# Modulated transformer block: attention and convolution mixer, gated feed-forward

A Trainium2 kernel in Tile, and a series of changes to it. Each change is traced through the code, then its result is given.

The kernel streams its weight matrices through numbered slots: each slot's weights are loaded into a `raw` tile, split into `hi` and `lo` F32R halves two slots ahead, and multiplied by TensorE in the slot's `go`. Per slot, the main loop runs the registered tasks (evacuations, convolutions, norms, gate sums) before those matmuls, ordered by class. The up-projection keeps four `zp` banks open per group, and between its slots the half slots of the down-projection accumulate into three ("A") or four ("B") `u` banks, out of eight PSUM banks in all. The residual rows `x1` are spilled to `out` and loaded back by `unspill` for the last phase, which starts at slot `LAST0`. Tile makes the semaphores, and slots of a tag are given in the order of first writes.

## The inputs

The reference program's inputs, by name, type and shape:

~~~text
x: float32 [1, 256, 2048]
c: float32 [1, 2048]
w_ada: float32 [1, 2048, 12288]
b_ada: float32 [1, 12288]
norm1_g: float32 [1, 2048]
w_in: float32 [1, 2048, 6144]
q_norm_g: float32 [1, 128]
k_norm_g: float32 [1, 128]
conv_w: float32 [1, 3, 1024]
conv_b: float32 [1, 1024]
attn_out_g: float32 [1, 1024]
conv_out_g: float32 [1, 1024]
w_out: float32 [1, 2048, 2048]
norm2_g: float32 [1, 2048]
w_ffn_up: float32 [1, 2048, 11264]
ffn_conv_w: float32 [1, 3, 11264]
ffn_conv_b: float32 [1, 11264]
w_ffn_down: float32 [1, 5632, 2048]
~~~

## The kernel

This version passes the check below. Parts that the changes do not touch are left out, as marked.

~~~python
from contextlib import ExitStack
import concourse.bass as bass
import concourse.tile as tile
from concourse import mybir
from concourse.masks import make_identity
from concourse._compat import with_exitstack
F32 = mybir.dt.float32
F32R = mybir.dt.float32r
AF = mybir.ActivationFunctionType
ALU = mybir.AluOpType
AX = mybir.AxisListType
P = 128
D = 2048
S = 256
NK = D // P
ATT = 1024
HD = 128
NH = 8
DFF = 5632
EPS = 1e-6
SCALE = HD ** -0.5
NEG = -1e30
SH1, SC1, G1, SH2, SC2, G2 = range(6)
CFG = {'plan': [['a', 0, 6], ['b', 0, 6],
          ['x', [6, 7, 8, 9, 10, 11, 12, 13, 14, 15, 16, 17, 18, 19, 20, 21],
           [[0, 1, 2, 3], [4, 5, 6, 7], [8, 9, 10, 11]], [[0, 'A'], [1, 'A'], [0, 'B'], [1, 'B']],
           [[1, 2, 3], [1, 2, 3], [1, 2, 3], [1, 2, 3], [1, 2, 3], [1, 2, 3], [1, 2, 3], [1, 2, 3], [1, 2, 3],
            [1, 2, 3], [1, 2, 3], [1, 2, 3], [1, 2, 3], [1, 2, 3], [1, 2, 3], [1, 2, 3]]]],
 'last': 12,
 'gate_rows': [24, 28, 32, 36, 40, 44, 48, 52, 56, 60, 64, 68, 72, 76, 80, 84],
 'unit_act': [0, 1, 2, 3, 4, 5, 6, 7],
 'join': [[-8, -6], [4, 6]],
 'ada': [[0, 2, 256, False, 0, 5], [2, 0, 2048, False, 26, 22], [5, 0, 2048, False, 40, 32],
         [0, 8, 512, True, 11, 12], [3, 8, 512, False, 55, 7], [4, 0, 1024, False, 23, 22], [0, 4, 512, True, 4, 6],
         [0, 12, 512, False, 17, 4], [1, 4, 512, False, 3, 7], [4, 12, 512, False, 67, 8], [1, 8, 1024, False, 9, 8],
         [1, 2, 256, True, 1, 2], [4, 8, 512, False, 64, 8], [3, 0, 1024, False, 46, 10]],
 'bufs': [42, 6, 6, 3, 3],
 'turns': [['c', 0, 2], ['v', 0, 2], ['g', 0, 2], ['x', 0, 2], ['q', 0, 2], ['q', 2, 4], ['c', 2, 4], ['k', 0, 4],
           ['g', 2, 4], ['x', 2, 4], ['x', 4, 8], ['v', 2, 4], ['g1', 4, 8], ['k1', 4, 8], ['v0', 4, 8], ['c', 4, 8],
           ['g0', 4, 8], ['v1', 4, 8], ['q1', 4, 8], ['q0', 4, 16], ['k0', 4, 8], ['k0', 8, 16], ['v0', 8, 16],
           ['q1', 8, 12], ['q1', 12, 16], ['k1', 8, 16], ['v1', 8, 16], ['c0', 8, 16], ['x0', 8, 16], ['g0', 8, 16],
           ['x1', 8, 16], ['c1', 8, 16], ['g1', 8, 16]],
 'fill': [[3, 12]],
 'fill_at': [0, 14, 11],
 'tr3': 0,
 'keep': {},
 'taps': [1, 0, 22],
 'sslag': 1,
 'split': 8,
 'heads': [2, 8, 8, 4, 5, 5, 4, 4],
 'head_steps': [1, 1, 2, 3, 5],
 'conv': [[1, 3, 3, 3, 5, 8, 8, 8], [1, 2, 3, 2, 2, 3, 5, 5]],
 'qk': [[3, 5], [3, 7]],
 'norms': [52, 55],
 'x1': 47,
 'fcols': 14,
 'vload': 17,
 'slag': [[1, 3], [8, 12]],
 'hold': [1, 1, 0],
 'evac': [1, 1, 1],
 'sq': [5, 8, 2],
 'tr': [4, 7, 3],
 'part': 2,
 'up': [0, 1, 3],
 'gate': [7, 8, 14, 15],
 'cls': {'add': 2,
         'h2_rest': 1,
         'att_n': 1,
         'qk_norm': 0,
         'out_norm': 0,
         'cols': -1,
         'conv_q': 0,
         'att_q': -1,
         'up_gate': 2,
         'hold_a': 2,
         'spread': 1,
# ... lines 77 to 96 left out
         'conv_c': -1,
         'evac_in': 0,
         'qk_root': 0,
         'evac_out': -1,
         'bias': -1,
         'add_bias': -1,
         'up_silu': 2,
         'ss_cols': -1,
         'sum_rows': 1,
         'evac_sum': -1,
         'join_load': 1,
         'join_sum': 2},
 'up0': [[1, 2, 4], [0, 3, 4], [0, 2, 2], [0, 1, 3], [2, 2, 4], [2, 4, 6]],
 'la': 2,
 'near': 3,
 'h2_wide': 12,
 'direct': 4,
 'spill': [8, 3],
 'back': [2, 3, 8, 9],
 'x_first': [1, 2, 3, 4, 6, 8, 9, 10, 11, 12, 13, 14, 18, 20, 21, 22, 26, 27, 30, 31, 34, 37, 42, 43, 44, 45, 47, 48,
             49, 50, 51, 53, 56, 60, 61, 62, 65, 66, 67, 69, 74, 80, 82],
 'h_act': True,
 'h_lag': 0,
 'hi_late': [1, 2, 3, 9, 11, 12, 17, 18, 19, 20, 22, 23, 28, 30, 31, 39, 42, 44, 45, 47, 49, 51, 53, 54, 56, 57, 59,
             61, 65, 66, 70, 71, 72, 76, 77, 78, 79, 80, 82, 83],
 'first_hi': True,
 'cut': [4, 4, 4, 4, 4],
 'fold': 3,
 'twos': [],
 'part_lead': [4, 3, 2],
 'far': None,
 'sums_lead': 2,
 'sums_after': True}
@with_exitstack
def tile_block(
    ctx: ExitStack,
    tc: tile.TileContext,
    x, c, w_ada, b_ada, norm1_g, w_in, q_norm_g, k_norm_g, conv_w, conv_b,
    attn_out_g, conv_out_g, w_out, norm2_g, w_up, fcw, fcb, w_down, out,
):
    nc = tc.nc
    mm = nc.tensor.matmul
    act = nc.scalar.activation
    V = nc.vector
    const = ctx.enter_context(tc.tile_pool(name="const", bufs=1))
    sb = ctx.enter_context(tc.tile_pool(name="sb", bufs=1))
    ps = ctx.enter_context(tc.tile_pool(name="ps", bufs=1, space=bass.MemoryType.PSUM))
    ctx.enter_context(tc.manual_schedule())
    def bank(name):
        return ps.tile([P, 512], F32, tag="b", bufs=8, name=name)
    N_T2K, N_T1K, N_RAW, N_HL, N_T4K = CFG["bufs"]
    def t2k(name, dt=F32):
        return sb.tile([P, 512], dt, tag="t2k", bufs=N_T2K, name=name)
    def t1k(name, dt=F32):
        return sb.tile([P, 256], dt, tag="t1k", bufs=N_T1K, name=name)
    def small(n, name):
        return sb.tile([P, n], F32, tag="small", bufs=16, name=name, padded_shape=[P, 32])
    def t4k(name, dt=F32):
        return sb.tile([P, 1024], dt, tag="t4k", bufs=N_T4K, name=name)
    def rows(t, srcs, queue):
        at = 0
        for src, r in srcs:
            queue.dma_start(t[at:at + r, :], src)
            at += r
    def by_p(v):
        return v.rearrange("(r p) -> r p", p=P)
# ... lines 163 to 166 left out
    ident = const.tile([P, P], F32, name="ident")
    make_identity(nc, ident)
    ones = const.tile([P, P], F32, name="ones")
    nc.vector.memset(ones, 1.0)
    onesr = const.tile([P, P], F32R, name="onesr")
    V.tensor_copy(onesr, ones)
    mask = const.tile([P, P], F32, name="mask")
# ... lines 174 to 176 left out
    maskb, identb = (const.tile([P, P], mybir.dt.bfloat16, name=n) for n in ("maskb", "identb"))
# ... lines 178 to 180 left out
    def to_cols(v, n, name):
        p = bank("pv_" + name)
        nc.tensor.transpose(p[:, :n], v[:n, :], ident[:n, :n])
        t = const.tile([P, n], F32, name=name)
        act(t, p[:, :n], AF.Copy)
        return t
    def rsqrt_a(ss, n, scale):
        m, t = small(n, "rsm"), small(n, "rst")
        V.tensor_scalar(m, ss, scale, EPS, op0=ALU.mult, op1=ALU.add)
        act(t, m, AF.Sqrt)
        return m, t
    def rsqrt_b(r, m, t):
        V.reciprocal(out=r, in_=t)
        V.scalar_tensor_tensor(out=t, in0=r, scalar=-0.5, in1=r, op0=ALU.mult, op1=ALU.mult)
        V.tensor_tensor(out=t, in0=t, in1=m, op=ALU.mult)
        V.scalar_tensor_tensor(out=r, in0=t, scalar=1.5, in1=r, op0=ALU.add, op1=ALU.mult)
    def rsqrt(r, ss, n, scale):
        rsqrt_b(r, *rsqrt_a(ss, n, scale))
    pending, ready = [], []
    def want(issue, key=None):
        pending.append((issue, key))
    def load_next():
        if not pending:
            return
        issue, key = pending.pop(0)
# ... lines 206 to 208 left out
        t = sb.tile([P, 4, 512], F32, tag="raw", bufs=N_RAW, name="raw")
        issue(t)
        ready.append((key, t))
    def take(key):
        n = [k for k, _ in ready].index(key)
        return ready.pop(n)[1]
    def w_load(w, k0, nk, cols):
        def issue(t):
            if len(cols) == 1:
                a, n = cols[0]
                nc.sync.dma_start(
                    t[:, :nk, :n], w[0, k0 * P:(k0 + nk) * P, a:a + n].rearrange("(k p) f -> p k f", p=P))
            else:
                at = 0
                for a, n in cols:
                    nc.sync.dma_start(
                        t[:, :nk, at:at + n],
                        w[0, k0 * P:(k0 + nk) * P, a:a + n].rearrange("(k p) f -> p k f", p=P))
                    at += n
        return issue
    splits, halfway = [], []
    held = []
    def weight_sums(n):
        t = take(("w", n))
        V.tensor_tensor(out=t[:, 1::2], in0=t[:, 1:3], in1=t[:, 3:4].to_broadcast([P, 2, 512]), op=ALU.add)
        V.tensor_tensor(out=t[:, 2], in0=t[:, 1], in1=t[:, 2], op=ALU.add)
        V.tensor_tensor(out=t[:, 0], in0=t[:, 0], in1=t[:, 2], op=ALU.add)
        held.append(t)
    def split_hi(i, gate=None):
        half = slots[i][1]
        t = held.pop(0) if half == "B" else take(("w", i))
        n = {"A": 3, "B": 4}.get(half, half)
        if gate is not None:
            w = t[:, :n]
            V.tensor_tensor(out=w, in0=w, in1=gB[gate].unsqueeze(1).to_broadcast([P, n, 512]), op=ALU.mult)
        hi = sb.tile([P, 4, 512], F32R, tag="hi", bufs=N_HL, name="hi")
        act(hi[:, :n], t[:, :n], AF.Copy)
        halfway.append((t, hi, n))
    def split_lo():
        t, hi, n = halfway.pop(0)
        lo = sb.tile([P, 4, 512], F32R, tag="lo", bufs=N_HL, name="lo")
        V.tensor_tensor(out=lo[:, :n], in0=t[:, :n], in1=hi[:, :n].bitcast(F32), op=ALU.subtract)
        splits.append((hi, lo))
        load_next()
    csil = const.tile([P, NK], F32, name="csil")
    crep = const.tile([P, NK, 32], F32, name="crep")
    A1 = const.tile([P, NK], F32, name="A1")
    B1 = const.tile([P, NK], F32, name="B1")
    A2 = const.tile([P, NK], F32, name="A2")
    B2 = const.tile([P, NK], F32, name="B2")
    class Ada:
        def __init__(self, part, c0, n, pe):
            self.part, self.c0, self.n, self.pe = part, c0, n, pe
            self.rows = 2048 // n
            self.tiles = NK // self.rows
            self.nch = n // P
            self.acc = None
            self.two = []
        def want(self, r):
            a = self.part * D + self.c0 * P
            k0 = r * self.rows
            def issue(t):
                nc.sync.dma_start(self.view(t), w_ada[0, k0 * P:(k0 + self.rows) * P, a:a + self.n]
                                  .rearrange("(k p) f -> p k f", p=P))
            return issue
        def home(self):
            what = f"ada{self.part}_{self.c0}"
            self.acc = sb.tile([P, 4, 512], F32, tag="raw", bufs=N_RAW, name=what).rearrange("p a b -> p (a b)")
            nc.gpsimd.memset(self.acc, 0.0)
            a = self.part * D + self.c0 * P
            nc.gpsimd.dma_start(self.acc[0:1, :], b_ada[0:1, a:a + self.n])
        def view(self, t):
            return t.rearrange("p a b -> p (a b)").rearrange("p (k f) -> p k f", f=self.n)
        def consume(self, r):
            t = self.view(take((self, r)))
            if r == 0 and self.acc is None:
                what = f"ada{self.part}_{self.c0}"
                self.acc = (bank(what) if self.pe else t4k(what) if self.n > 512 else t2k(what))[:, :self.n]
            for j in range(self.rows):
                i = self.rows * r + j
                if self.pe:
                    q = 32 * (j % 4)
                    mm(self.acc[q:q + 32, :], crep[:, i, :], t[:, j, :],
                       start=(r == 0 and j < 4), stop=(r == self.tiles - 1 and j >= self.rows - 4),
                       tile_position=(0, q))
                elif i == 0 and self.n <= 1024:
                    V.tensor_scalar(self.acc, t[:, j, :], csil[:, i:i + 1], None, op0=ALU.mult)
                else:
                    V.scalar_tensor_tensor(out=self.acc, in0=t[:, j, :], scalar=csil[:, i:i + 1],
                                           in1=self.acc, op0=ALU.mult, op1=ALU.add)
            load_next()
        def gate(self):
            return self.part in (G1, G2)
        def evac(self):
            if self.pe:
                ev = t2k(f"adae{self.part}_{self.c0}")[:, :self.n]
                act(ev, self.acc, AF.Copy)
                self.acc = ev
        def sum_rows(self):
            p = bank(f"adab{self.part}")
            for j in range(4):
                q = slice(32 * j, 32 * j + 32)
                mm(p[q, :], ones[:, :32], self.acc[:, 512 * j:512 * j + 512], start=True, stop=True,
                   tile_position=(0, 32 * j))
            r = t2k(f"adar{self.part}")
# ... lines 314 to 317 left out
        def spread(self):
            i = int(self.part == G2)
            nc.gpsimd.dma_start(self.acc, gsum[i:i + 1, :].to_broadcast([P, D]))
            for f in range(4):
                gB[self.part, f] = self.acc[:, 512 * f:512 * f + 512]
        def cols(self, bare=False):
            m = self.nch
            z = small(8, "adaz")[:, :m]
# ... lines 326 to 349 left out
    gsum = nc.dram_tensor("gate_sums", (2, D), F32, kind="Internal").ap()
    gB = {}
    slots, tasks, extra = [], {}, {}
    def at(i, f, *a):
        tasks.setdefault(i, []).append((CFG["cls"].get(f.__name__, 0), f, a))
# ... lines 355 to 359 left out
    QK = ["q0", "k0", "v0", "q1", "k1", "v1"]
    CV = ["c0", "x0", "g0", "c1", "x1", "g1"]
    COL = {"q0": 0, "q1": 1, "k0": 2, "k1": 3, "v0": 4, "v1": 5, "g0": 6, "g1": 7, "c0": 8, "c1": 9,
           "x0": 10, "x1": 11}
    def halves(v):
        return v[:, :256], v[:, 256:]
    def mm_tok(key, hi, lo, kts, nk, first, last, by_t=False, halves=False):
        if first:
            mainp[key] = [bank(f"m{key}{t}") for t in range(3 if halves else 2)]
# ... lines 369 to 393 left out
    def pair_load(k, f):
        def issue(t):
            n = 1 if not slots_begun else 2
            slots_begun.append(f)
            for j in range(0, 2, n):
                nc.sync.dma_start(t.rearrange("p (k h) f -> p k (h f)", k=2)[:, j:j + n],
                                  w_in[0, (k + j) * P:(k + j + n) * P, COL[f] * 512:COL[f] * 512 + 1024]
                                  .rearrange("(k p) f -> p k f", p=P))
        return issue
# ... lines 403 to 414 left out
    for i, (fs, k) in enumerate(turns):
        def near(f, d):
            u = uses[f]
            n = u.index(i) + d
            return 0 <= n < len(u) and abs(u[n] - i) <= CFG["keep"].get(f, CFG["near"])
        def go(hi, lo, fs=fs, k=k, new=[not near(f, -1) for f in fs], end=[not near(f, 1) for f in fs]):
            m = 4 // len(fs)
            for h, f in enumerate(fs):
                mm_tok(f, hi[:, h::len(fs)], lo[:, h::len(fs)], [hT[k + j] for j in range(m)], m, new[h], end[h])
        def go_first(hi, lo, fs=fs, end=[not near(f, 1) for f in fs]):
            for f in fs:
                mainp[f] = [bank(f"m{f}{t}") for t in range(2)]
# ... lines 427 to 440 left out
    N_IN = len(slots)
    mixT = {}
    x1, x1T = {}, {}
    ss2 = const.tile([P, 4, 2], F32, name="ss2")
    rAC = {}
    def load_x():
        for t in range(2):
            for f in range(4):
                x1[t, f] = t2k(f"x1_{t}{f}")
                nc.sync.dma_start(x1[t, f], x[0, t * P:(t + 1) * P, f * 512:(f + 1) * 512])
    def evac_a(f):
        done.add("ea")
        for t in range(2):
            y = t2k(f"y{f}{t}")
            V.scalar_tensor_tensor(out=y, in0=mainp["A", f][t], scalar=rAC["A"][:, t:t + 1], in1=gB[G1, f],
                                   op0=ALU.mult, op1=ALU.mult)
            V.tensor_tensor(out=x1[t, f], in0=y, in1=x1[t, f], op=ALU.add)
    ya = {}
    def hold_a(f):
        assert ("A", f) in done
        for t in range(2):
            ya[t, f] = t2k(f"y{f}{t}")
            act(ya[t, f], mainp["A", f][t], AF.Copy, scale=rAC["A"][:, t:t + 1])
# ... lines 464 to 472 left out
    def sq_out(f):
        assert f"ev{f}" in done
        done.add(f"sq{f}")
        for t in range(2):
            act(t2k("x1s"), x1[t, f], AF.Square, accum_out=ss2[:, f, t:t + 1])
    def rows_of(t, f):
        return out[0, t * P:(t + 1) * P, f * 512:(f + 1) * 512]
    def spill(f):
        assert f"sq{f}" in done and f"tr{f}" in done
        for t in range(2):
            nc.scalar.dma_start(rows_of(t, f), x1.pop((t, f)))
    def unspill(f):
        for t in range(2):
            x1[t, f] = t2k(f"x1_{t}{f}")
            nc.sync.dma_start(x1[t, f], rows_of(t, f))
# ... lines 488 to 498 left out
    def ss_part():
        assert {"sq0", "sq1", "sq2"} <= done
        done.add("part")
        V.tensor_reduce(out=ss2[:, 3], in_=ss2[:, :3].rearrange("p f t -> p t f"), axis=AX.X, op=ALU.add)
        V.tensor_scalar(ss2[:, 3], ss2[:, 3], 1.0 / D, EPS, op0=ALU.mult, op1=ALU.add)
        act(small(2, "pre"), ss2[:, 3], AF.Sqrt)
# ... lines 505 to 507 left out
        def go(hi, lo, part=part, f=f, k=k, tf=n == len(seq) - 1):
            mm_tok((part, f), hi, lo, [mixT[k + j] for j in range(4)], 4, k % 8 == 0, k % 8 == 4, tf, (part, f) == ("C", 3))
            if k % 8 == 4:
                done.add((part, f))
# ... lines 512 to 522 left out
    N_OUT = len(slots)
    h2T, gT, zp = {}, {}, {}
    nrm = {}
    def evac_c(f):
# ... lines 527 to 530 left out
        y = [t2k(f"z{f}{t}") for t in range(2)]
        def one(t, s, i):
            V.scalar_tensor_tensor(out=y[t][:, s], in0=g[i][:, :s.stop - s.start], scalar=r[:, t:t + 1], in1=gB[G1, f][:, s],
                                   op0=ALU.mult, op1=ALU.mult)
# ... lines 535 to 539 left out
        def root(t, i):
            V.scalar_tensor_tensor(out=m[:, t:t + 1], in0=q[:, i:i + 1], scalar=1.0 / D, in1=ss2[:, 3, t:t + 1],
                                   op0=ALU.mult, op1=ALU.add)
            act(nrm["t"][:, t:t + 1], m[:, t:t + 1], AF.Sqrt)
# ... lines 544 to 551 left out
    def diag(t):
        r = nrm["r"][:, t:t + 1]
        rsqrt_b(r, nrm["m"][:, t:t + 1], nrm["t"][:, t:t + 1])
        nrm["d", t] = t1k("n2d")[:, :P]
        V.tensor_scalar(nrm["d", t], ident, r, None, op0=ALU.mult)
# ... lines 557 to 571 left out
    def h2_rest(ks):
        h2_chunks(ks, rB[0])
# ... lines 574 to 608 left out
    def pair(t):
        return t.rearrange("p (k t) -> p k t", k=2)
# ... lines 611 to 615 left out
    for f in range(4):
        at(N_OUT + CFG["spill"][0] + f * CFG["spill"][1], spill, f)
    def conv3(b, y, w, bias, i, taps):
        for j in range(2):
            s = slice(j * 256, j * 256 + 256)
            act(y[:, s], b[:, s], AF.Identity, bias=bias[:, i + j:i + j + 1], scale=w[2][:, i + j:i + j + 1])
        for d in (1, 2):
            if d > taps:
                for j in range(2):
                    o, v = (e[:, j * 256:j * 256 + 256] for e in (y, b))
# ... lines 626 to 633 left out
    ub, uy = {}, {}
    def up_sum(grp, one):
        new = grp not in ub
        if one:
            if new:
                ub[grp] = [t2k(f"ub{grp}") for _ in range(2)]
# ... lines 640 to 659 left out
    def up_conv(grp):
        uy[grp] = [t2k(f"uy{grp}") for _ in range(2)]
        for w in range(2):
            conv3(ub[grp][w], uy[grp][w], fcols[:3], fcols[3], w * 44 + 2 * grp, CFG["taps"][1] if grp < CFG["taps"][2] else 0)
        del ub[grp]
    def up_silu(grp):
        act(uy[grp][0], uy[grp][0], AF.Silu)
# ... lines 667 to 676 left out
    def part_hi(grp, half):
        g = gS[grp] if half == "B" else gW[grp]
        rounded[grp] = t2k(f"gh{grp}", F32R)
        act(rounded[grp], g, AF.Copy)
    def part_lo(grp, half):
# ... lines 682 to 685 left out
        if half == "A":
            gA[grp] = v[0], v[3], v[2]
        elif half == "B":
            gU[grp] = v[3], v[1], v[2], v[0]
        else:
            for j in range(2):
                gT[2 * grp + j] = (hi[:, j * 256:(j + 1) * 256], lo[:, j * 256:(j + 1) * 256])
    def up_gate(grp):
        g, u = uy.pop(grp)
        V.tensor_tensor(out=g, in0=g, in1=u, op=ALU.mult)
        gW[grp] = g
    dacc = {}
    gated = {}
    def fold(f):
        return f >= CFG["fold"]
    def evac_down(f):
        assert f"gd{f}" in done
        for t in range(2):
            y = t2k(f"d{f}{t}")
# ... lines 705 to 714 left out
    def gate_down(f):
        done.add(f"gd{f}")
        for t in range(2):
            V.tensor_tensor(out=dacc[t, f], in0=dacc[t, f], in1=gB[G2, f], op=ALU.mult)
            V.tensor_tensor(out=x1[t, f], in0=dacc[t, f], in1=x1[t, f], op=ALU.add)
    scr = nc.dram_tensor("down_sums", (2, 8, P, 512), F32, kind="Internal").ap()
# ... lines 721 to 733 left out
    def join_load(cp):
        joined[cp] = [t2k("ju") if (cp, j) in summed else None for j in range(8)]
        for j, y in enumerate(joined[cp]):
            if y is not None:
                nc.sync.dma_start(y, scr[cp, j])
    def join_sum(cp):
        p2, q3, p1, q4, q7, q6, q5, x22 = joined.pop(cp)
        sub, add = ALU.subtract, ALU.add
        if p1 is not None:
            for o, x, y, f in ((q6, q6, p1, sub), (p2, p2, p1, add), (q7, q6, q7, sub), (q6, q6, q5, sub),
                               (q4, q4, q7, sub), (q7, q7, q5, sub), (q3, q3, q6, add)):
                V.tensor_tensor(out=o, in0=x, in1=y, op=f)
            if x22 is None:
                x22 = q7
            else:
# ... lines 749 to 751 left out
    STD = {(0, 0): 0, (0, 1): 1, (1, 0): 3, (1, 1): 7}
    USE = {"s": (0, 1, 3, 7), "A": (0, 1, 2), "B": (3, 4, 5, 6)}
    def down_std(seg, cp, grp, ends):
        def go(hi, lo):
            for low in (False, True):
                for k in range(2):
                    for n in range(2):
                        for t in range(2):
                            j = STD[t, n]
                            key = seg, cp, j
                            a, b = (v[:, t * P:(t + 1) * P] for v in gT[2 * grp + k])
                            if low:
                                mm(bank_of(key), a, lo[:, 2 * k + n], start=False, stop=j in ends and k == 1)
                            else:
                                mm(bank_of(key), a, hi[:, 2 * k + n], start=key not in begun, stop=False)
                                begun.add(key)
                                mm(bank_of(key), b, hi[:, 2 * k + n], start=False, stop=False)
        return go
    def down_unit(seg, cp, grp, half, ends):
        def go(hi, lo):
            st = (gU if half == "B" else gA)[grp]
            for low in (False, True):
                for n, j in enumerate(USE[half]):
                    key, (a, b) = (seg, cp, j), st[n]
                    if low:
                        mm(bank_of(key), a, lo[:, n], start=False, stop=j in ends)
                    else:
                        mm(bank_of(key), a, hi[:, n], start=key not in begun, stop=False)
                        begun.add(key)
                        mm(bank_of(key), b, hi[:, n], start=False, stop=False)
        return go
    def bank_of(key):
        seg, cp, j = key
        m = mainp.setdefault(("U", seg, cp), {})
        if j not in m:
            m[j] = bank(f"u{j}")
        return m[j]
    UNITS = {grp for ph in CFG["plan"] if ph[0] == "x" for batch in ph[2] for grp in batch}
    def pair_w(grp, cp, half=None):
        def issue(t):
            if half == "A":
                w = w_down[0, :, cp * 1024:(cp + 1) * 1024]
                nc.sync.dma_start(t[:, :2].rearrange("p a b -> p (a b)"), w[2 * grp * P:(2 * grp + 1) * P])
                nc.sync.dma_start(t[:, 2], w[(2 * grp + 1) * P:(2 * grp + 2) * P, :512])
                return
            nc.sync.dma_start(t.rearrange("p (k h) f -> p k (h f)", k=2),
                              w_down[0, 2 * grp * P:(2 * grp + 2) * P, cp * 1024:(cp + 1) * 1024]
                              .rearrange("(k p) f -> p k f", p=P))
        return issue
    cut = [CFG["split"]]
    UP_SLOTS, LATE = [], set()
    def up_slots(grp, ka, kb, one, hold, between=None):
        for k in range(ka, kb, 4):
            def go(hi, lo, k=k):
                if k == ka:
                    zp[grp] = [bank(f"z{grp}_{ft}") for ft in range(4)]
                begins, ends = k == ka, k + 4 == kb
                order = [(j, ft) for j in range(4) for ft in range(4)]
                if kb - ka == NK and (begins or ends):
                    order = [(j, ft) for ft in range(4) for j in range(4)]
                if one:
                    for j in range(4):
                        for ft in range(4):
                            o, a = zp[grp][ft][:, :256], slice(ft * P, (ft + 1) * P)
                            for w, v in ((hi, 0), (hi, 1), (lo, 0)):
                                mm(o, w[:, j, a], h2T[k + j][:, v * 256:v * 256 + 256],
                                   start=begins and j == 0 and w is hi and not v,
                                   stop=ends and j == 3 and w is lo)
                    return
                wide = [e + (1,) for e in order]
                low = [e + (0,) for e in order]
                if begins and ends:
                    run = wide[:4] + low + wide[4:]
                elif begins or between or not ends and k // 4 % 2 == 0:
                    run = wide + low
                else:
                    run = low + wide
                for j, ft, w in run:
                    late = run[-1][2] == 0
                    if w:
                        mm(zp[grp][ft], hi[:, j, ft * P:(ft + 1) * P], h2T[k + j],
                           start=begins and j == 0, stop=ends and j == 3 and not late)
                    else:
                        mm(zp[grp][ft][:, :256], lo[:, j, ft * P:(ft + 1) * P], h2T[k + j][:, :256],
                           start=False, stop=ends and j == 3 and late)
            UP_SLOTS.append(len(slots))
            slots.append((w_load(w_up, k, 4, [(grp * 256, 256), (DFF + grp * 256, 256)]), 4, go))
            if k + 4 == kb:
                at(len(slots), up_sum, grp, one)
            if between:
                between(k // 4)
        if kb == NK:
            lag = CFG["up0"][grp] if grp < len(CFG["up0"]) else [0, 1, 1] if grp == 21 else CFG["up"]
            for n, f in zip(lag, (up_conv, up_silu, up_gate)):
                at(UP_SLOTS[-1] + 1 + hold + n, f, grp)
    def half_slot(seg, cp, half, grp, end):
        n = len(slots)
        if not cp:
            ls, lh, ll = CFG["part_lead"]
            if half == "A":
                at(n - ls, part_s, grp)
            at(n - lh, part_hi, grp, half)
            at(n - ll, part_lo, grp, half)
        slots.append((pair_w(grp, cp, half), half, down_unit(seg, cp, grp, half, USE[half] if end else ())))
        if end:
            LATE.add(len(slots))
            for j in USE[half]:
                at(len(slots), evac_sum, seg, cp, j)
    for n, (what, *a) in enumerate(CFG["plan"]):
        if what == "x":
# ... lines 862 to 864 left out
            for i, grp in enumerate(ups):
                def between(k):
                    for m in range(places[i].count(k)):
                        if todo:
                            half_slot(*todo.pop(0))
                up_slots(grp, 0, NK, False, 0, between)
            assert not todo
            continue
        for grp in range(*a):
            ka, kb = {"a": (0, CFG["split"]), "b": (CFG["split"], NK), "u": (0, NK)}[what]
            up_slots(grp, ka, kb, what == "a" and grp < CFG["direct"], 0)
    for f in range(4):
        at(len(slots) + CFG["gate"][f], gate_down, f)
        at(len(slots) + CFG["back"][f], unspill, f)
    for cp in range(2):
        at(len(slots) + CFG["join"][cp][0], join_load, cp)
        at(len(slots) + CFG["join"][cp][1], join_sum, cp)
    ka, kb = 2 * CFG["last"], DFF // P
    parts = []
    for f in range(0, 4, 2):
        k = ka
        for n in CFG["cut"]:
            parts += [(f, k, n), (f + 1, k, n)]
            k += n
        assert k == kb
    LAST0 = len(slots)
    for grp in range(CFG["last"], DFF // P // 2):
        n = len(slots) + next(i for i, (f, k, m) in enumerate(parts) if k <= 2 * grp < k + m)
        ls, lh, ll = CFG["part_lead"]
        at(n - lh, part_hi, grp, "s")
        at(n - ll, part_lo, grp, "s")
    for f, k, n in parts:
        def go(hi, lo, f=f, k=k, n=n):
            last = k + n == kb
            mm_tok(("D", f), hi, lo, [gT[k + j] for j in range(n)], n, k == ka, last, last, f == 3)
        if fold(f):
            gated[len(slots)] = (G2, f)
        slots.append((w_load(w_down, k, n, [(f * 512, 512)]), n, go))
        if k + n == kb:
            at(len(slots), evac_down, f)
    ready_at = {}
    def spread_loads(g, a, span, late=0):
        for r in range(g.tiles):
            s = a + (r // 2 * 2 if (g.part, g.c0) in CFG["twos"] else r) * span // g.tiles
            if g.part == G2:
                s = UP_SLOTS[CFG["gate_rows"][r]]
            extra.setdefault(s, []).append((g, r))
        at(s + 1, g.evac)
        s += late
        if g.gate():
            assert g.n == D
            at(s + CFG["slag"][g.part == G2][0], g.sum_rows)
            at(s + CFG["slag"][g.part == G2][1], g.spread)
        else:
            at(s + 2, g.cols)
        ready_at.update({(g.part, g.c0 + k): s + 2 for k in range(g.nch)})
    ada_init = [Ada(SC1, 0, 256, True), Ada(SH1, 0, 256, True)]
    def h_chunks(ks):
        assert all((part, k) in done for k in ks for part in (SC1, SH1))
        for k in ks[::2]:
            t, hi, lo = t2k("hf"), t2k(f"h{k}", F32R), t2k(f"hl{k}", F32R)
            for j in range(2):
                s = slice(j * 256, (j + 1) * 256)
                act(t[:, s], xnT[k // 2][:, s], AF.Identity, scale=A1[:, k + j:k + j + 1], bias=B1[:, k + j:k + j + 1])
# ... lines 929 to 932 left out
    for part, c0 in CFG["fill"]:
        g = Ada(part, c0, 512, True)
        fill += [(g, r) for r in range(g.tiles)]
    n0, n1, n2 = CFG["fill_at"]
    extra.setdefault(N_OUT - 1, []).extend(fill[:n0])
    fill_a, fill_b = fill[n0:n0 + n1], fill[n0 + n1:n0 + n1 + n2]
    for i, (g, r) in enumerate(fill):
        if i >= n0 + n1 + n2:
            extra.setdefault(N_OUT + (i - n0 - n1 - n2) // 2, []).append((g, r))
        if r == g.tiles - 1:
# ... lines 943 to 945 left out
            ready_at.update({(g.part, g.c0 + k): a + 1 for k in range(4)})
    for part, c0, n, pe, a, span, *late in CFG["ada"]:
        spread_loads(Ada(part, c0, n, pe), a, span, *late)
    by_slot = {}
    for k in range(2, NK):
# ... lines 951 to 956 left out
    ssq = const.tile([P, 32], F32, name="ssq")
    rqk = const.tile([P, 32], F32, name="rqk")
    ssA = const.tile([P, 2], F32, name="ssA")
    def col(which, t, h):
        return (h // 4) * 16 + (0 if which == "q" else 8) + t * 4 + h % 4
    def qk_stat(f):
        which, half = f[0], int(f[1])
        done.add(f + "s")
        assert f in done
        for t in range(2):
            y = t2k("sqj")
# ... lines 968 to 971 left out
    def qk_rs(half):
        return ssq[:, 16 * half:16 * half + 16], rqk[:, 16 * half:16 * half + 16]
    rs = {}
    def qk_root(half):
        assert f"q{half}s" in done and f"k{half}s" in done
        rs[half] = rsqrt_a(qk_rs(half)[0], 16, 1.0 / HD)
    def qk_norm(half):
        rsqrt_b(qk_rs(half)[1], *rs[half])
        done.add(f"qk{half}")
        i = col("q", 0, 4 * half)
        V.tensor_scalar(rqk[:, i:i + 8], rqk[:, i:i + 8], SCALE, None, op0=ALU.mult)
        for t in range(2):
            i = col("k", t, 4 * half)
# ... lines 985 to 988 left out
    ssC = const.tile([P, 2], F32, name="ssC")
    def att_t(h):
        assert f"qk{h // 4}" in done
        p = bank(f"at{h}")
        for i, w in enumerate("qk"):
# ... lines 994 to 1000 left out
    def att_s(h):
        qT, kT = att[h]
        p = bank(f"as{h}")
        mm(p[:, :128], qT[:, :128], kT[:, :128], start=True, stop=False)
        mm(p[:, :128], identb, maskb, start=False, stop=True)
        mm(p[:, 128:384], qT[:, 128:], kT, start=True, stop=False)
        mm(p[:, 256:384], identb, maskb, start=False, stop=True)
        s = t2k("s")[:, :384]
        m, z = small(2, "m"), small(2, "z")
# ... lines 1010 to 1016 left out
    def att_n(h):
        s, z, _ = att[h]
        r = small(2, "r")
        V.reciprocal(out=r, in_=z)
        act(s[:, :128], s[:, :128], AF.Copy, scale=r[:, 0:1])
        act(s[:, 128:], s[:, 128:], AF.Copy, scale=r[:, 1:2])
        att[h] = (s,)
    def att_p(h):
# ... lines 1025 to 1029 left out
        act(pt, p[:, :384], AF.Copy)
        att[h] = pt, None, None, None
    def att_o(h):
        assert f"v{h // 4}" in done
        pt, *_, none = att[h]
        assert none is None and len(_) == 2
        p = bank(f"ao{h}")
        v = [pacc[f"v{h // 4}", t][:, (h % 4) * P:(h % 4 + 1) * P] for t in range(2)]
        mm(p[:, :256], v[0], pt[:, :256], start=True, stop=False)
        mm(p[:, 128:256], v[1], pt[:, 256:], start=False, stop=True)
        both = h // 2 in two
        if not both:
            two[h // 2] = t2k("my"), t2k("sq")
        y, q = two[h // 2]
        one = slice(h % 2 * 256, h % 2 * 256 + 256)
        act(y[:, one], p[:, :256], AF.Copy, scale=gain["A"][:, h:h + 1])
        act(q[:, one], p[:, :256], AF.Square)
        if both:
            hi, lo = t2k("mixh", F32R), t2k("mixl", F32R)
# ... lines 1049 to 1072 left out
    def att_q(h):
        assert h % 2 and h in mixT and h - 1 in mixT
        done.update((f"ss{h - 1}", f"ss{h}"))
        add_square("A", two[h // 2][1], len([1 for g in range(8) if f"ss{g}" in done]) == 2,
                   all(f"ss{g}" in done for g in range(8)))
    def out_norm(w, s):
        assert "ss" + w in done
        r = const.tile([P, 2], F32, name="r" + w)
        rsqrt(r, s, 2, 1.0 / ATT)
        rAC[w] = r
# ... lines 1083 to 1098 left out
    def conv_p(half):
        assert f"c{half}" in done and f"x{half}" in done
        done.add(f"p{half}")
        for t in range(2):
            a, b = pacc[f"c{half}", t], pacc[f"x{half}", t]
            V.tensor_tensor(out=a, in0=a, in1=b, op=ALU.mult)
    def tr_tok(f, h):
        p = bank(f"tr{f}{h}")
        for k in range(2):
            for t in range(2):
                nc.tensor.transpose(p[:, k * 256 + t * P:k * 256 + (t + 1) * P],
                                    pacc[f, t][:, (2 * h + k) * P:(2 * h + k + 1) * P], ident)
        return p
    def conv_c(half, h):
        assert f"p{half}" in done
        p, c = t2k("cp"), t2k("cv")
        act(p, tr_tok(f"c{half}", h), AF.Copy)
        i = 4 * half + 2 * h
        conv3(p, c, gain["cw"], gain["cb"], i, CFG["taps"][0])
        cv[half, h] = c
    def conv_g(half, h):
        assert f"g{half}" in done
        done.add(f"gm{half}{h}")
        V.tensor_tensor(out=cv[half, h], in0=tr_tok(f"g{half}", h), in1=cv[half, h], op=ALU.mult)
    def conv_m(half, h):
        assert f"gm{half}{h}" in done
        c = cv.pop((half, h))
        hi, lo, y = t2k("mixh", F32R), t2k("mixl", F32R), t2k("my")
# ... lines 1127 to 1134 left out
    def conv_q(half):
        done.add(f"cq{half}")
        for h in range(2):
            add_square("C", cq.pop((half, h)), half == 0 and h == 0, half == 1 and h == 1)
# ... lines 1139 to 1151 left out
    LA = CFG["la"]
    consume = []
    FAR = CFG["far"]
    def ahead(i):
        a, b = (n + LA + (FAR is not None and n > FAR) for n in (i, i + 1))
        return [n for n in range(a, b) if n < len(slots)]
    steps = [("a", g, r) for g in ada_init for r in range(g.tiles)]
# ... lines 1159 to 1173 left out
    for t in range(2):
        r = sb.tile([P, 4, 512], F32, tag="hi", bufs=N_HL, name="xr").rearrange("p a b -> p (a b)")
# ... lines 1176 to 1183 left out
    junk = sb.tile([P, 4, 512], F32, tag="lo", bufs=N_HL, name="j1").rearrange("p a b -> p (a b)")
# ... lines 1185 to 1187 left out
    def xn_tr(*js, ts=(0, 1)):
        for t in ts:
            for j in js:
                if j not in xnP:
                    xnP[j] = bank(f"xn{j}")
                for k in range(2):
# ... lines 1194 to 1203 left out
    for t in range(2):
        d = t1k("n1d")[:, :P]
        V.tensor_scalar(d, ident, r1[:, t:t + 1], None, op0=ALU.mult)
        mm(pr[:, t * P:(t + 1) * P], ones, d, start=True, stop=True)
    rT = t1k("n1rT")
    act(rT, pr[:, :256], AF.Copy)
    def xn_norm(*js):
        for j in js:
            xnT[j] = t2k(f"xnT{j}")
            V.tensor_tensor(out=xnT[j].rearrange("p (k t) -> p k t", k=2), in0=xnP.pop(j).rearrange("p (k t) -> p k t", k=2),
                            in1=rT.unsqueeze(1).to_broadcast([P, 2, 256]), op=ALU.mult)
# ... lines 1215 to 1226 left out
    hi, lo = (sb.tile([P, 4, 512], F32R, tag=g, bufs=N_HL, name=g) for g in ("hi", "lo"))
# ... lines 1228 to 1236 left out
    else:
        act(hi[:, s], w[:, s], AF.Copy)
    z, _ = ada_init[1].cols(True)
    for k, (s, h, hk) in enumerate(parts):
        act(hT[k][0], h, AF.Identity, bias=z[:, k:k + 1])
        if not k:
            act(hi[:, parts[1][0]], w[:, parts[1][0]], AF.Copy)
    for k, (s, h, hk) in enumerate(parts):
# ... lines 1245 to 1263 left out
    def ffn_cols():
        v1c = to_cols(vecs[0], 66, "v1c")
        gain.update(n2=v1c[:, 0:16], cw=[v1c[:, 16 + 8 * k:24 + 8 * k] for k in range(3)], cb=v1c[:, 40:48],
                    A=v1c[:, 48:56], C=v1c[:, 56:64], q=v1c[:, 64:65], k=v1c[:, 65:66])
        for k, v in enumerate(vecs[1:]):
            fcols.append(to_cols(v, 88, f"fc{k}"))
    at(CFG["vload"], load_v)
    at(CFG["vload"] + CFG["fcols"], ffn_cols)
    for i in range(len(slots)):
        hi_late = i == N_OUT or i in CFG["hi_late"] or i in LATE
        last = i in CFG["x_first"]
        if not hi_late and not last:
            for n in ahead(i):
                split_hi(n, gated.get(n))
        now[0] = i
        todo = sorted(tasks.pop(i, []), key=lambda e: e[0])
        for c, f, a in todo:
            if c < 2:
                f(*a)
        if not last:
            for n in ahead(i):
                if hi_late:
                    split_hi(n, gated.get(n))
                m = n + CFG["sums_lead"]
                if m < len(slots) and slots[m][1] == "B" and not CFG["sums_after"]:
                    weight_sums(m)
                split_lo()
                if m < len(slots) and slots[m][1] == "B" and CFG["sums_after"]:
                    weight_sums(m)
        for c, f, a in todo:
            if c == 2:
                f(*a)
        hi, lo = splits.pop(0)
        slots[i][2](hi, lo)
        for g, r in extra.get(i, []):
            g.consume(r)
        if last:
            for n in ahead(i):
                split_hi(n, gated.get(n))
                split_lo()
                m = n + CFG["sums_lead"]
                assert m >= len(slots) or slots[m][1] != "B"
    for i in sorted(tasks):
        for _, f, a in sorted(tasks[i], key=lambda e: e[0]):
            f(*a)
_INS = ['x', 'c', 'w_ada', 'b_ada', 'norm1_g', 'w_in', 'q_norm_g', 'k_norm_g', 'conv_w', 'conv_b',
        'attn_out_g', 'conv_out_g', 'w_out', 'norm2_g', 'w_ffn_up', 'ffn_conv_w', 'ffn_conv_b',
        'w_ffn_down']
_OUTS = [((1, 256, 2048), 'float32')]
def kernel(**inputs):
    import numpy as _np
    import concourse.bacc as _bacc
    import concourse.tile as _tile
    from concourse import mybir as _mybir
    from concourse.bass_utils import run_bass_kernel_spmd as _run
    nc = _bacc.Bacc("TRN2", target_bir_lowering=False, num_devices=1)
    arrays, args = {}, []
    for name in _INS:
        a = _np.ascontiguousarray(inputs[name])
        arrays[f"in_{name}_dram"] = a
        args.append(nc.dram_tensor(f"in_{name}_dram", a.shape, _mybir.dt.from_np(a.dtype), kind="ExternalInput").ap())
    for i, (shape, dtype) in enumerate(_OUTS):
        dt = _mybir.dt.from_np(_np.dtype(dtype))
        args.append(nc.dram_tensor(f"out_{i}_dram", shape, dt, kind="ExternalOutput").ap())
# ... lines 1328 to 1333 left out
~~~

## The check

Each version is built for the chip and then run in the instruction-level simulator with its race detector on. The run must end, and the outputs must be finite and agree with the reference within bounds. A version can fail by a data race (a PSUM bank conflict among them), a semaphore race, a deadlock, NaN or inf, wrong values, a read of memory that it has not written, or a refusal by the build. The simulator fills memory that was never written with NaN and refuses most reads of bytes that still belong to an earlier tile. Tile gives a tile its slot at its first write; tiles of one tag take their slots in the order in which the code first writes them, while other ready work may be reordered; a deadlock over slots is found when the kernel is built.

## Change 1, to the kernel above

~~~diff
--- before.py
+++ after.py
@@ -44,7 +44,7 @@
  'fill_at': [0, 14, 11],
  'tr3': 0,
  'keep': {},
- 'taps': [1, 0, 22],
+ 'taps': [1, 2, 22],
  'sslag': 1,
  'split': 8,
  'heads': [2, 8, 8, 4, 5, 5, 4, 4],
@@ -112,7 +112,7 @@
  'h2_wide': 12,
  'direct': 4,
  'spill': [8, 3],
- 'back': [2, 3, 8, 9],
+ 'back': [1, 2, 9, 10],
  'x_first': [1, 2, 3, 4, 6, 8, 9, 10, 11, 12, 13, 14, 18, 20, 21, 22, 26, 27, 30, 31, 34, 37, 42, 43, 44, 45, 47, 48,
              49, 50, 51, 53, 56, 60, 61, 62, 65, 66, 67, 69, 74, 80, 82],
  'h_act': True,
@@ -124,9 +124,7 @@
  'fold': 3,
  'twos': [],
  'part_lead': [4, 3, 2],
- 'far': None,
- 'sums_lead': 2,
- 'sums_after': True}
+ 'far': None}
 @with_exitstack
 def tile_block(
     ctx: ExitStack,
@@ -800,7 +798,7 @@
         return issue
     cut = [CFG["split"]]
     UP_SLOTS, LATE = [], set()
-    def up_slots(grp, ka, kb, one, hold, between=None):
+    def up_slots(grp, ka, kb, one, hold, between=lambda n: None):
         for k in range(ka, kb, 4):
             def go(hi, lo, k=k):
                 if k == ka:
@@ -822,24 +820,22 @@
                 low = [e + (0,) for e in order]
                 if begins and ends:
                     run = wide[:4] + low + wide[4:]
-                elif begins or between or not ends and k // 4 % 2 == 0:
+                elif begins or not ends and k // 4 % 2 == 0:
                     run = wide + low
                 else:
                     run = low + wide
                 for j, ft, w in run:
-                    late = run[-1][2] == 0
                     if w:
                         mm(zp[grp][ft], hi[:, j, ft * P:(ft + 1) * P], h2T[k + j],
-                           start=begins and j == 0, stop=ends and j == 3 and not late)
+                           start=begins and j == 0, stop=ends and j == 3)
                     else:
                         mm(zp[grp][ft][:, :256], lo[:, j, ft * P:(ft + 1) * P], h2T[k + j][:, :256],
-                           start=False, stop=ends and j == 3 and late)
+                           start=False, stop=False)
             UP_SLOTS.append(len(slots))
             slots.append((w_load(w_up, k, 4, [(grp * 256, 256), (DFF + grp * 256, 256)]), 4, go))
             if k + 4 == kb:
                 at(len(slots), up_sum, grp, one)
-            if between:
-                between(k // 4)
+            between(k // 4)
         if kb == NK:
             lag = CFG["up0"][grp] if grp < len(CFG["up0"]) else [0, 1, 1] if grp == 21 else CFG["up"]
             for n, f in zip(lag, (up_conv, up_silu, up_gate)):
@@ -1284,12 +1280,9 @@
             for n in ahead(i):
                 if hi_late:
                     split_hi(n, gated.get(n))
-                m = n + CFG["sums_lead"]
-                if m < len(slots) and slots[m][1] == "B" and not CFG["sums_after"]:
-                    weight_sums(m)
                 split_lo()
-                if m < len(slots) and slots[m][1] == "B" and CFG["sums_after"]:
-                    weight_sums(m)
+                if n + 1 < len(slots) and slots[n + 1][1] == "B":
+                    weight_sums(n + 1)
         for c, f, a in todo:
             if c == 2:
                 f(*a)
@@ -1301,8 +1294,7 @@
             for n in ahead(i):
                 split_hi(n, gated.get(n))
                 split_lo()
-                m = n + CFG["sums_lead"]
-                assert m >= len(slots) or slots[m][1] != "B"
+                assert n + 1 >= len(slots) or slots[n + 1][1] != "B"
     for i in sorted(tasks):
         for _, f, a in sorted(tasks[i], key=lambda e: e[0]):
             f(*a)
~~~

The change raises `taps[1]`, moves the `unspill` slots, sums "B" weights one slot ahead, alternates wide and low matmul order and drops the late `stop`. Two things are to be checked: whether `weight_sums(n + 1)` puts each tile in `held` before `split_hi` pops it, and whether in every `zp` bank the `start` matmul is issued first and the `stop` matmul last.

`FAR` is None and `LA` is 2, so pass i of the main loop splits only slot n = i + 2. `weight_sums(n + 1)` appends the tile of slot i + 3 to `held`, and pass i + 1 pops it in `split_hi`. Inside a pass `split_hi(n)` stands before `weight_sums(n + 1)`, with `hi_late` too, so `held` never has two tiles and `pop(0)` finds the right one. Passes in `x_first` make no sums, but their largest i is 82, so n + 1 is 85, and the "x" phase starts at slot 48 + 16 + 12 + 12 = 88. No "B" sum is skipped. The `unspill` slots stay ahead of `gate_down`: `LAST0` + 1, 2, 9 and 10 against + 7, 8, 14 and 15.

With `one`, the hi matmul with v = 0 and j = 0 comes first and the lo matmul with j = 3 last. Otherwise a chain of two slots runs `wide + low`, then `low + wide`. The "x" chain over k = 0, 4, 8, 12 begins with wide, low, wide, low. So each bank's first matmul is wide with j = 0 and its last is wide with j = 3, exactly those that carry `start` and `stop`.

Verdict: it passes the check.

Result: the version passed the check.

## Change 2, to the kernel above

~~~diff
--- before.py
+++ after.py
@@ -24,10 +24,10 @@
 CFG = {'plan': [['a', 0, 6], ['b', 0, 6],
           ['x', [6, 7, 8, 9, 10, 11, 12, 13, 14, 15, 16, 17, 18, 19, 20, 21],
            [[0, 1, 2, 3], [4, 5, 6, 7], [8, 9, 10, 11]], [[0, 'A'], [1, 'A'], [0, 'B'], [1, 'B']],
-           [[1, 2, 3], [1, 2, 3], [1, 2, 3], [1, 2, 3], [1, 2, 3], [1, 2, 3], [1, 2, 3], [1, 2, 3], [1, 2, 3],
-            [1, 2, 3], [1, 2, 3], [1, 2, 3], [1, 2, 3], [1, 2, 3], [1, 2, 3], [1, 2, 3]]]],
+           [[0, 0, 1, 1, 2, 2, 3, 3], [1, 3], [1, 3], [1, 3], [1, 3], [0, 0, 1, 1, 2, 2, 3, 3], [1, 3], [1, 3],
+            [1, 3], [1, 3], [0, 0, 1, 1, 2, 2, 3, 3], [1, 3], [1, 3], [1, 3], [1, 3], []]]],
  'last': 12,
- 'gate_rows': [24, 28, 32, 36, 40, 44, 48, 52, 56, 60, 64, 68, 72, 76, 80, 84],
+ 'gate_rows': [25, 26, 27, 28, 30, 31, 32, 34, 36, 45, 46, 47, 48, 66, 67, 68],
  'unit_act': [0, 1, 2, 3, 4, 5, 6, 7],
  'join': [[-8, -6], [4, 6]],
  'ada': [[0, 2, 256, False, 0, 5], [2, 0, 2048, False, 26, 22], [5, 0, 2048, False, 40, 32],
@@ -907,7 +907,8 @@
         for r in range(g.tiles):
             s = a + (r // 2 * 2 if (g.part, g.c0) in CFG["twos"] else r) * span // g.tiles
             if g.part == G2:
-                s = UP_SLOTS[CFG["gate_rows"][r]]
+                n = CFG["gate_rows"][r]
+                s = UP_SLOTS[n] if n < len(UP_SLOTS) else LAST0 + n - len(UP_SLOTS)
             extra.setdefault(s, []).append((g, r))
         at(s + 1, g.evac)
         s += late
~~~

The change regroups the half slots in the plan, makes the `gate_rows` after the first earlier and lets a gate row fall past `UP_SLOTS`. Two things are to be checked: whether a `bank` can come free for the G2 `sum_rows` while the `zp` and `u` accumulations of its new slot are open, and whether `part_s`, `part_hi` and `part_lo` run after `up_gate` for each group.

`UP_SLOTS` has 12 + 12 + 64 = 88 entries and the last gate row is 68, the first slot s of group 17. With `[1, 3]`, s + 2 and s + 5 are half slots; group 18 has up slots s + 6, 7, 9, 10 and half slots s + 8 and s + 11. The eleven groups before took 40 half slots, so these four are `[0, 'B']` of the third batch, open in u3 to u6 until `evac_sum` at s + 12. `sum_rows`, of class 1, runs at s + 8 before that slot's matmuls. Four z18 banks and four `u` banks fill tag "b", 8 of 8.

Its matmul needs a ninth. `up_sum` frees z18 at s + 11, after matmuls of s + 9 and s + 10. `tc.manual_schedule()`, by its name, leaves the order to the code, and the Trainium skill's TensorE page has matmuls run in program order, so those wait behind `sum_rows`. The circle is closed.

The group parts are in order: counted from the first "x" slot X, `up_gate` of groups 0 to 3 is at X - 6, - 4, - 4, - 1 and `part_s` at X - 3, - 2, + 0, + 1.

Verdict: it deadlocks.

Result: the version deadlocked.

~~~text
DeadlockException: Deadlock detected!
Tile adab5_8633 (needed by I-8634, InstMatmult from kernel.py::311) is waiting for a slot of tag 'b' of pool 'ps' (bufs=8); all of that tag's slots are held by u3_8399, u4_8402, u5_8405, u6_8408, z18_0_8552, z18_1_8553, z18_2_8554, z18_3_8555.
Tile raw_8668 (needed by I-8669, InstDMACopy from kernel.py::224) is waiting for a slot of tag 'raw' (without tag= or offset=, a tile's tag is its name) of pool 'sb' (bufs=6); all of that tag's slots are held by ada5_0_5100, raw_8460, raw_8513, raw_8548, raw_8592, raw_8646.
If the tiles on a line above must be live at the same time, raise bufs= for their tag or give some of them another tag.
  line 1329, in kernel: with _tile.TileContext(nc) as tc:
~~~

## Change 3, on top of change 1

~~~diff
--- before.py
+++ after.py
@@ -44,7 +44,7 @@
  'fill_at': [0, 14, 11],
  'tr3': 0,
  'keep': {},
- 'taps': [1, 2, 22],
+ 'taps': [1, 0, 22],
  'sslag': 1,
  'split': 8,
  'heads': [2, 8, 8, 4, 5, 5, 4, 4],
@@ -55,7 +55,7 @@
  'x1': 47,
  'fcols': 14,
  'vload': 17,
- 'slag': [[1, 3], [8, 12]],
+ 'slag': [[1, 3], [2, 5]],
  'hold': [1, 1, 0],
  'evac': [1, 1, 1],
  'sq': [5, 8, 2],
~~~

The change sets `taps[1]` back to 0 and moves the G2 `sum_rows` and `spread` to two and five slots after the last gate row. Two things are to be checked: whether a `bank` can come free for `sum_rows` beside the `zp` and `u` banks open there, and whether `conv3` with no `taps` computes both shifted terms from `ub` into `uy`.

Gate row 84 is the sixty-first "x" up slot, the first slot s of group 21. With `[1, 2, 3]`, its up slots are s, s + 1, s + 3, s + 5 and its half slots s + 2, s + 4, s + 6. The four z21 banks open at s and are read by `up_sum` at s + 6. The last four of the 48 half slots are `[1, 'B']`; the first of them is group 20's third, at s - 1, so u3 to u6 are open until `evac_sum` at s + 7. `sum_rows` has class 1 and runs at s + 2, before that slot's matmuls, with 8 of 8 banks taken.

Its matmul waits for a bank. z21 still needs the matmuls of s + 3 and s + 5, and `u` those of s + 2, s + 4 and s + 6. All are later in the code, which `tc.manual_schedule()` keeps, so TensorE reaches none of them. No bank comes free.

`conv3` is in order: with 0, d = 1 and d = 2 both pass `if d > taps:`, which binds `o, v` to halves of `uy` and `ub`. The bank alone stops the kernel.

Verdict: it deadlocks.

Result: the version deadlocked.

~~~text
DeadlockException: Deadlock detected!
Tile adab5_9291 (needed by I-9292, InstMatmult from kernel.py::309) is waiting for a slot of tag 'b' of pool 'ps' (bufs=8); all of that tag's slots are held by u3_9179, u4_9182, u5_9185, u6_9188, z21_0_9202, z21_1_9203, z21_2_9204, z21_3_9205.
Tile raw_9323 (needed by I-9324, InstDMACopy from kernel.py::217) is waiting for a slot of tag 'raw' (without tag= or offset=, a tile's tag is its name) of pool 'sb' (bufs=6); all of that tag's slots are held by ada5_0_4924, raw_9159, raw_9199, raw_9239, raw_9245, raw_9304.
If the tiles on a line above must be live at the same time, raise bufs= for their tag or give some of them another tag.
  line 1320, in kernel: with _tile.TileContext(nc) as tc:
~~~
